# A change to a kernel

A Trainium2 kernel in Tile. Each change is traced through the code before it is run; then its result is given, and at the end why.

## The reference

~~~python
import numpy as np
def setup_inputs():
    batch, seq, dim = 32, 256, 1024
    return {
        "x": np.random.randn(batch, seq, dim).astype(np.float32),
        "y": np.random.randn(batch, seq, dim).astype(np.float32),
    }
def reference(x: np.ndarray, y: np.ndarray) -> np.ndarray:
    batch, seq, dim = x.shape
    result = np.zeros((batch, seq, dim * 2), dtype=np.float32)
    result[..., 0::2] = x
    result[..., 1::2] = y
    return result.astype(np.float32)
import numpy as _np_drawn
_drawn = setup_inputs
def setup_inputs():
    _np_drawn.random.seed(255864058)
    return _drawn()
~~~

## The kernel

This version passes the check below.

~~~python
import concourse.bass as bass
import concourse.tile as tile
from concourse import mybir
def _interleave(nc, x, y, out):
    P = 128
    W = 8192
    H = W // 2
    total = 1
    for s in x.shape:
        total *= s
    n = total // (P * W)
    assert n * P * W == total
    def rows(ap, names, k):
        flat = ap.rearrange("b s d -> (b s d)")
        return flat[k * names : (k + 1) * names].rearrange("(p w) -> p w", p=P)
    fp32 = mybir.dt.float32
    xt = [nc.alloc_sbuf_tensor(f"xt{b}", [P, W], fp32).ap() for b in (0, 1)]
    yt = [nc.alloc_sbuf_tensor(f"yt{b}", [P, W], fp32).ap() for b in (0, 1)]
    ot = [nc.alloc_sbuf_tensor(f"ot{b}", [P, W], fp32).ap() for b in (0, 1)]
    xsem = [nc.alloc_semaphore(f"xsem{b}") for b in (0, 1)]
    hsem = nc.alloc_semaphore("hsem")
    ysem = [nc.alloc_semaphore(f"ysem{b}") for b in (0, 1)]
    woven = nc.alloc_semaphore("woven")
    osem = [nc.alloc_semaphore(f"osem{b}") for b in (0, 1)]
    xs = [rows(x, P * W, k) for k in range(n)]
    ys = [rows(y, P * W, k) for k in range(n)]
    os_ = [rows(out, 2 * P * W, k) for k in range(n)]
    Q = W // 4
    def parts(k, h):
        return [slice(0, W)] if k or h else [slice(0, Q), slice(Q, W)]
    def stored(k, h):
        return 16 * sum(len(parts(j, h)) for j in range(k))
    nc.sync.dma_start(out=xt[0][:, :H], in_=xs[0][:, :H]).then_inc(xsem[0], 16)
    nc.scalar.dma_start(out=xt[0][:, H:], in_=xs[0][:, H:]).then_inc(hsem, 16)
    for k in range(n):
        b = k % 2
        if k >= 2:
            nc.sync.wait_ge(woven, 4 * (k - 2) + 3)
        if k:
            nc.sync.dma_start(out=xt[b], in_=xs[k]).then_inc(xsem[b], 16)
        if k >= 2:
            nc.sync.wait_ge(woven, 4 * (k - 2) + 4)
        nc.sync.dma_start(out=yt[b], in_=ys[k]).then_inc(ysem[b], 16)
    for k in range(n):
        b = k % 2
        for h in (0, 1):
            c = slice(h * H, (h + 1) * H)
            if h == 0:
                nc.vector.wait_ge(xsem[b], 16 * (k // 2 + 1))
            elif k == 0:
                nc.vector.wait_ge(hsem, 16)
            if k:
                nc.vector.wait_ge(osem[h], stored(k, h))
            nc.vector.tensor_copy(out=ot[h][:, 0::2], in_=xt[b][:, c]).then_inc(woven, 1)
            if h == 0:
                nc.vector.wait_ge(ysem[b], 16 * (k // 2 + 1))
            nc.vector.tensor_copy(out=ot[h][:, 1::2], in_=yt[b][:, c]).then_inc(woven, 1)
    for k in range(n):
        for h in (0, 1):
            nc.scalar.wait_ge(woven, 4 * k + 2 * h + 2)
            for c in parts(k, h):
                nc.scalar.dma_start(
                    out=os_[k][:, h * W : (h + 1) * W][:, c], in_=ot[h][:, c]
                ).then_inc(osem[h], 16)
    nc.scalar.wait_ge(osem[0], stored(n, 0))
    used = sorted(s.num for s in [*xsem, hsem, *ysem, woven, osem[0]])
    assert used == list(range(used[0], used[-1] + 1)), used
    nc.scalar.sem_clear(range(used[0], used[-1] + 1))
    nc.sync.nop(nofuse=True).wait_op(osem[1], stored(n, 1), "sem-ge").then_inc(
        osem[1], -stored(n, 1)
    )
def kernel_body(tc, x, y, out):
    nc = tc.nc
    tc.close()
    tc.compile()
    _interleave(nc, x, y, out)
    blocks = nc.main_func.blocks
    for engine in (mybir.EngineType.SP, mybir.EngineType.Activation):
        opening = blocks[0].instructions
        at, moved = next(
            (b, i)
            for b in blocks[1:]
            for i in b.instructions
            if i.engine == engine and i.opcode == "DMACopy"
        )
        assert not (moved.sync_info and moved.sync_info.on_wait)
        body = at.instructions
        body.remove(moved)
        gate = next(
            n
            for n, i in enumerate(opening)
            if i.engine == engine and i.opcode == "Drain"
        )
        opening.insert(gate, moved)
        at.instructions = body
        blocks[0].instructions = opening
_INS = ['x', 'y']
_OUTS = [((32, 256, 2048), 'float32')]
def kernel(**inputs):
    import numpy as _np
    import concourse.bacc as _bacc
    import concourse.tile as _tile
    from concourse import mybir as _mybir
    from concourse.bass_utils import run_bass_kernel_spmd as _run
    nc = _bacc.Bacc("TRN2", target_bir_lowering=False, num_devices=1)
    arrays, args = {}, []
    for name in _INS:
        a = _np.ascontiguousarray(inputs[name])
        if a.dtype.kind in "iu":
            a = a.astype(_np.int64)
        arrays[f"in_{name}_dram"] = a
        args.append(nc.dram_tensor(f"in_{name}_dram", a.shape, _mybir.dt.from_np(a.dtype), kind="ExternalInput").ap())
    for i, (shape, dtype) in enumerate(_OUTS):
        dt = _mybir.dt.from_np(_np.dtype(dtype))
        args.append(nc.dram_tensor(f"out_{i}_dram", shape, dt, kind="ExternalOutput").ap())
    with _tile.TileContext(nc) as tc:
        kernel_body(tc, *args)
    r = _run(nc, [arrays], core_ids=[0])
    got = tuple(r.results[0][f"out_{i}_dram"] for i in range(len(_OUTS)))
    return got[0]
~~~

## The check

Each version is built for the chip and then run in the instruction-level simulator with its race detector on. The run must end, and the outputs must be finite and agree with the reference within bounds. A version can fail by a data race, a semaphore race, a deadlock, NaN or inf, wrong values, a read of memory that it has not written, or a refusal by the build. The simulator fills memory that was never written with NaN and refuses most reads of bytes that still belong to an earlier tile. Tile gives a tile its slot at its first write; tiles of one tag take their slots in the order in which the code first writes them, while other ready work may be reordered; a deadlock over slots is found when the kernel is built.

## Change 1, to the kernel above

~~~diff
--- before.py
+++ after.py
@@ -17,6 +17,7 @@
     xt = [nc.alloc_sbuf_tensor(f"xt{b}", [P, W], fp32).ap() for b in (0, 1)]
     yt = [nc.alloc_sbuf_tensor(f"yt{b}", [P, W], fp32).ap() for b in (0, 1)]
     ot = [nc.alloc_sbuf_tensor(f"ot{b}", [P, W], fp32).ap() for b in (0, 1)]
+    spare = nc.alloc_sbuf_tensor("spare", [8, 16], fp32).ap()
     xsem = [nc.alloc_semaphore(f"xsem{b}") for b in (0, 1)]
     hsem = nc.alloc_semaphore("hsem")
     ysem = [nc.alloc_semaphore(f"ysem{b}") for b in (0, 1)]
@@ -58,10 +59,13 @@
     for k in range(n):
         for h in (0, 1):
             nc.scalar.wait_ge(woven, 4 * k + 2 * h + 2)
+            if k == h == 0:
+                nc.scalar.dma_start(out=spare, in_=xs[0][:8, :16]).then_inc(hsem, 16)
             for c in parts(k, h):
                 nc.scalar.dma_start(
                     out=os_[k][:, h * W : (h + 1) * W][:, c], in_=ot[h][:, c]
                 ).then_inc(osem[h], 16)
+    nc.scalar.wait_ge(hsem, 32)
     nc.scalar.wait_ge(osem[0], stored(n, 0))
     used = sorted(s.num for s in [*xsem, hsem, *ysem, woven, osem[0]])
     assert used == list(range(used[0], used[-1] + 1)), used
~~~

### Trace

1. Hunk 1 adds `spare`, an SBUF tensor of shape [8, 16] fp32, outside any pool. Hunk 2 adds, in the scalar store loop at k == h == 0, after the wait on `woven`, a DMA from `xs[0][:8, :16]` into `spare` that adds 16 to `hsem`. It also adds `nc.scalar.wait_ge(hsem, 32)` before the final `osem[0]` wait and the `sem_clear`.

2. Space. W = 8192 fp32 is 32768 bytes per partition; six tensors give 196608 bytes, which is 192 KiB. `spare` takes 16 * 4 = 64 bytes on each partition. The Trainium skill's SBUF page gives about 208 KiB usable after the descriptor scratch, so 196672 bytes against 212992 leaves about 16 KiB. Space closes.

3. Shapes. total = 32*256*1024 = 8388608; P*W = 1048576; n = 8. `xs[0]` is [128, 8192], so `[:8, :16]` is [8, 16] fp32, equal to `spare`. The source is DRAM, the destination SBUF, no cast, issued from the Activation queue: a legal plain copy.

4. Data accesses. `spare` is written once and read by nothing. `xs[0]` is an input that nothing writes. The kernel cannot finish with it in flight if `wait_ge(hsem, 32)` holds. No data conflict appears.

5. Semaphore `hsem`. Increments: the first, `nc.scalar.dma_start(out=xt[0][:, H:], ...)`, by 16; the second, the spare load, by 16. Waits: vector `wait_ge(hsem, 16)` at k = 0, h = 1, and scalar `wait_ge(hsem, 32)`. Question: can the spare load's increments meet the vector's wait for 16 before the first load has landed? Both are on the scalar queue, and completion there is not FIFO, so only a wait can order them.

6. The wait ahead of the spare load is `wait_ge(woven, 4*0 + 2*0 + 2)`, that is, 2. The vector order is: copy x h=0 (woven 1), copy y h=0 (woven 2), then `wait_ge(hsem, 16)` at h = 1, then copy x h=1 (woven 3). So woven = 2 is reached before the vector passes its `hsem` wait. Nothing makes the spare load start after that wait.

7. Does woven = 2 imply that the first `hsem` load has landed? The h = 0 copies wait on `xsem[0] >= 16`, given by the sync load of `xt[0][:, :H]`, and on `ysem[0] >= 16`, given by the sync load of `yt[0]`. Neither waits on `hsem`. The half loaded on the scalar queue may still be in flight when the scalar engine passes woven >= 2.

8. So the spare load can be issued while the first load is unfinished. The DMA page of the Trainium skill warns that when two DMAs in flight share one semaphore, a wait can pass on the later one's early engine completions. The spare load has outermost dimension 8, so at most k = 8 engines, and the sequencer writes the remaining 8 at once. The vector's threshold of 16 can then be made of 8 plus partial increments of the first load, with part of `xt[0][:, H:]` still not landed.

9. Question: does timing close it? The first load is 2 MiB and moved to the opening block; yt[0] is 4 MiB on the sync queue, issued after the whole of `xt[1]`? No: in the load loop k = 0 issues `yt[0]` first, then k = 1 issues `xt[1]`. In practice the 2 MiB load probably ends before the yt load, but that is duration, not an ordering. A detector working from ordering would report the wait of 16 as reachable by either increment.

10. If hsem reaches 32 before the vector reads, `wait_ge` still passes, so no hang. The scalar wait for 32 needs both increments, and both happen; the scalar engine has no dependence on a later instruction of itself. No deadlock.

11. Clearing. `sem_clear` covers xsem through osem[0], including `hsem`. The scalar `wait_ge(hsem, 32)` precedes it, so both increments are in. The vector's `hsem` wait is ordered ahead through `osem[0]`: the last stores wait on woven = 32, after all vector work. The allocation order is unchanged, so the `used` assertion holds.

12. Remaining places: the first stores of part 0 follow the spare load on the same queue with unchanged waits; `osem` counts are untouched, as the spare load raises only `hsem`.

13. Weighing: values likely come out right, since the 2 MiB load has time to land, and nothing hangs. The one fault is step 6 to 8: the vector's wait for `hsem` >= 16 can be met by two increments that nothing orders. With the race detector on, the expected first failure is a semaphore race on `hsem`; a data race on `xt[0][:, H:]` is the same fault's consequence and comes second.

Verdict before the run: it fails with a semaphore race (chance of passing: 9 in 100).

### Result

The version failed with a semaphore race.

~~~text
SemaphoreRace: Activation (I-176) increments semaphore 102:hsem from 16 to 32 and is not ordered after DVE (I-117)'s wait for it >= 16, which can be met by Activation (I-84) (incremented it to 16) and also by this update: on hardware the wait may pass after either.
~~~

## Trying a fix

Steps 6 to 8 found this fault: Activation I-176 is the spare load raising `hsem` from 16 to 32, I-84 is the moved half load of `xt[0]`, and DVE I-117 is the vector's wait for 16. The repair can order I-176 after that wait or after I-84's increment.

~~~diff
--- before.py
+++ after.py
@@ -61,4 +61,5 @@
             nc.scalar.wait_ge(woven, 4 * k + 2 * h + 2)
             if k == h == 0:
+                nc.scalar.wait_ge(hsem, 16)
                 nc.scalar.dma_start(out=spare, in_=xs[0][:8, :16]).then_inc(hsem, 16)
             for c in parts(k, h):
~~~

The scalar queue now waits for the first load's full 16 before it issues the spare load, so the second increment comes after the one that the vector's wait counts, and no early part of it can fill that count. The first load stands in the opening block and waits on nothing, so no cycle arises. Counts, space and the cleared range are unchanged. What remains is whether the detector accepts order after the counted increment. Chance of passing: 93 in 100.

The patched version passed the check.

The run confirms that a scalar wait for `hsem` >= 16 ahead of the spare load satisfies the detector; the patched version was not run on a chip. The patch cures the fault and keeps the whole change. It gives up an overlap: the k = 0, h = 0 stores behind the new wait are held for a half load they do not read. Issuing the spare load at k = 0, h = 1, after the wait for `woven` >= 4, would also order it; no run tested that.

## Why change 1 failed

The DMA page of the Trainium skill gives the rule: two DMAs in flight that share a semaphore can fill a count before the earlier one has landed. An added increment is safe when it is ordered after the wait, or after the increments that the wait counted. Before the change `hsem` had a single increment, which protected the vector's wait. On a chip the early pass could leave part of `xt[0][:, H:]` stale; how often is not known.

The trace in hindsight. Steps 6 to 8 decided it and hold: `woven` = 2 precedes the vector's `hsem` wait and does not imply that the first load landed. Recounted: n = 8388608 / 1048576 = 8; 4 * 8 = 32 `woven` increments; 8 + 8 = 16 for the early pass. The message settles the question of step 5. Step 11 reaches the right order by a wrong link: the last stores, behind the wait for `woven` >= 32, raise `osem[1]`, while the last stores that raise `osem[0]` stand behind `woven` >= 30. All vector work is ordered ahead of the clear by the scalar engine's own wait for `woven` >= 32. Step 9's remark that the 2 MiB load probably ends first is a guess on duration; step 13 repeats it for the values, but the verdict did not lean on it. The data race that step 13 put second was not reported, and the patched version, in which the spare load waits for the first load's 16, passed without one.

To carry over. When an increment is added on a semaphore that already has a wait for at least a count, and the wait is not meant to count it, check that the increment is ordered after that wait, or after the increments that the wait counts. An order after some earlier step of the waiting engine is not enough.
